# A change to a kernel

A Trainium2 kernel in raw Bass. Each change is traced through the code before it is run; then its result is given, and at the end why.

## The inputs

From the reference program:

~~~python
D_MODEL = 1024
BATCH = 1
SEQ = 512
DEPTH = 1
A_HEADS = 4
A_HEAD_DIM = 128
IDX_HEADS = 8
IDX_DIM = 64
TOPK_MAX = 256
B_HEADS = 4
B_KEY_DIM = 128
B_VAL_DIM = 128
B_CHUNK = 64
C_HEADS = 4
C_Q_RANK = 384
C_KV_RANK = 256
C_NOPE = 128
C_ROPE = 64
C_V = 128
ROPE_THETA = 10000.0
REL_BUCKETS = 32
REL_MAX_DIST = 128
D_FF = -(-8 * D_MODEL // (3 * 256)) * 256
QBLOCK = 128
EPS = 1e-6
N_BRANCH = 3
NEG_BIG = -1e30
LB_FLOOR = 1e-30
A_WIDTH = A_HEADS * A_HEAD_DIM
B_WIDTH = B_HEADS * B_VAL_DIM
C_WIDTH = C_HEADS * C_V
IN_SPLITS = (A_HEADS * A_HEAD_DIM, A_HEAD_DIM, A_HEAD_DIM,
             IDX_HEADS * IDX_DIM, IDX_DIM, IDX_HEADS,
             B_HEADS * B_KEY_DIM, B_HEADS * B_KEY_DIM,
             B_HEADS * B_VAL_DIM, B_HEADS * B_VAL_DIM,
             C_Q_RANK, C_KV_RANK, C_ROPE,
             N_BRANCH * D_MODEL)
IN_COLS = sum(IN_SPLITS)
ATTN_WIDTH = 512
N_HEADS = 8
HEAD_DIM = 64
N_KV_GROUPS = 2
HEADS_PER_GROUP = N_HEADS // N_KV_GROUPS
def setup_inputs(seed=0):
    out = dict(first_inputs(seed))
    for name, value in second_inputs(seed + 1).items():
        if name != "x":
            out[name + "_2"] = value
    return out
def setup_inputs(seed=0):
    import zlib
    import numpy as np
    out = dict(_drawn_inputs(seed))
    spreads = {}
    factors = {'mla_q_norm': 8.0,
     'mla_kv_norm': 8.0,
     'hgrn_out_norm': 8.0,
     'attn_norm': 4.16,
     'ffn_norm': 5.251,
     'final_norm': 2.828,
     'b_ada_2': 8.0,
     'norm_g_2': 8.0,
     'q_norm_g_2': 8.0,
     'k_cmp_norm_g_2': 8.0,
     'k_slc_norm_g_2': 8.0,
     'k_win_norm_g_2': 8.0,
     'cmp_pos_k_2': 8.0,
     'cmp_pos_v_2': 8.0,
     'cmp_w1_k_2': 5.345,
     'cmp_w2_k_2': 5.165,
     'ssm_a_re_2': 64.0,
     'ssm_a_im_2': 64.0,
     'ssm_log_dt_2': 64.0,
     'ssm_b_re_2': 64.0,
     'ssm_b_im_2': 64.0,
     'ssm_c_re_2': 64.0,
     'ssm_c_im_2': 64.0,
     'glu_w_2': 3.237,
     'glu_b_2': 180.244}
    for name, (base, spread) in spreads.items():
        noise = np.random.default_rng([zlib.crc32(name.encode()), seed]).standard_normal(out[name].shape)
        drawn = base * np.exp(spread * noise) if base else spread * noise
        out[name] = __import__('jax').numpy.asarray(drawn.astype(out[name].dtype))
    for name, factor in factors.items():
        out[name] = (out[name] * factor).astype(out[name].dtype)
    return out
~~~

## The kernel

This version passes the check below. Parts that the changes do not touch are left out, as marked.

~~~python
# ... lines 1 to 3 stand in the diff
from concourse import mybir
F32 = mybir.dt.float32
I32 = mybir.dt.int32
BF16 = mybir.dt.bfloat16
ALU = mybir.AluOpType
ACT = mybir.ActivationFunctionType
AX = mybir.AxisListType
P = 128
T = 512
NT = T // P
D = 1024
KD = D // P
NEG = -1e30
TAKEN = -3e38
EPS = 1e-6
CHUNK = 3072
SLOTS = 4
# ... lines 21 to 23 left out
NCMP = (T - 32) // 16 + 1
LEVELS = 7
TWO_PI = 2.0 * math.pi
ROUND = 1.5 * 2.0 ** 23
TWO_PI_IN = 6.283184
PI_IN = 3.141592
# ... lines 30 to 36 stand in the diff
    large = 16 + (np.log(dl / np.float32(16)) / np.float32(math.log(8)) * np.float32(16)).astype(np.int32)
    b = np.where(d < 16, d, np.minimum(large, 31))
    return [int(np.argmax(b >= n)) for n in range(1, 32)]
def constants():
# ... lines 41 to 58 left out
    tt = np.arange(T).reshape(NT, P).T[:, :, None]
# ... lines 60 to 63 left out
    c["misc"] = np.tile(np.array([-0.5, EPS, math.pi / 2, -LOG_FLOOR], np.float32), (P, 1))
# ... lines 65 to 71 left out
SPLITS2 = [512] + [128] * 6 + [512, 24, 512, 512]
NAMES2 = ["q", "kcr", "vcr", "ksl", "vsl", "kwn", "vwn", "za", "gbr", "u", "zs"]
AT2 = dict(zip(NAMES2, np.cumsum([0] + SPLITS2[:-1]).tolist()))
# ... lines 75 to 81 stand in the diff
        return np.concatenate([one, one])
    return np.arange(at[name] + P * i, at[name] + P * (i + 1))
def by_threes(tiles):
# ... lines 85 to 91 left out
def plan():
    out = [(f"proj1_{i}", len(c) * KD * P) for i, c in enumerate(by_threes(PROJ1))]
    out += [("rows1_av", KD * 200)]
    out += [(f"proj1b_{i}", len(c) * KD * P) for i, c in enumerate(by_threes(PROJ1B))]
    out += [(f"rows1_{n}", KD * 384) for n, _ in ROWS1B]
    out += [("qb", 3 * 768), ("kvb", 2 * 1024)]
    for j in range(8):
        out.append((f"gate_{j}", 3 * KD * P))
        if j % 2 == 0:
            out.append((f"up_{j // 2}", 2 * 3 * 4 * P))
    out += [(f"wout_{i}", len(c) * KD * P) for i, c in enumerate(by_threes(range(8)))]
    out += [(f"ff_{j}", 2 * KD * P) for j in range(NFF)]
    out += [(f"down_{j}", NFF * P) for j in range(8)]
# ... lines 105 to 112 stand in the diff
    out = np.zeros((len(plan()), P, CHUNK), np.float32)
    at = {n: i for i, (n, _) in enumerate(plan())}
    def put(name, block):
        out[at[name], :, :block.shape[1]] = block
    w = a["w_in"][0]
    for tag, tiles in (("proj1", PROJ1), ("proj1b", PROJ1B)):
        for i, c in enumerate(by_threes(tiles)):
            put(f"{tag}_{i}", np.concatenate([tiles_of(w, columns(n, k, AT1)) for n, k in c], 1))
    for n, parts in ROWS1 + ROWS1B:
        put(f"rows1_{n}", tiles_of(w, span(AT1, *parts)))
    h = np.arange(4)[:, None]
    put("qb", tiles_of(a["mla_w_qb"][0], np.concatenate([(h * 192 + np.arange(128)).ravel(), (h * 192 + 128 + np.arange(64)).ravel()])))
    put("kvb", tiles_of(a["mla_w_kvb"][0], np.concatenate([(h * 256 + np.arange(128)).ravel(), (h * 256 + 128 + np.arange(128)).ravel()])))
    for j in range(8):
        put(f"gate_{j}", np.concatenate([tiles_of(w, AT1["gate"] + D * b + P * j + np.arange(P)) for b in range(3)], 1))
        if j % 2 == 0:
            put(f"up_{j // 2}", np.concatenate([tiles_of(a[f"w_up_{b}"][0], P * (j + e) + np.arange(P)) for e in range(2) for b in "abc"], 1))
    for i, c in enumerate(by_threes(range(8))):
        put(f"wout_{i}", np.concatenate([tiles_of(a["w_out"][0], P * j + np.arange(P)) for j in c], 1))
        put(f"wout2_{i}", np.concatenate([tiles_of(a["w_out_2"][0], P * j + np.arange(P)) for j in c], 1))
    for j in range(NFF):
        put(f"ff_{j}", np.concatenate([tiles_of(a[n][0], P * j + np.arange(P)) for n in ("w_ffn_gate", "w_ffn_up")], 1))
    for j in range(8):
        put(f"down_{j}", tiles_of(a["w_ffn_down"][0], P * j + np.arange(P)))
        put(f"ada_{j}", np.concatenate([tiles_of(a["w_ada_2"][0], P * (3 * j + e) + np.arange(P)) for e in range(3)], 1))
    w2 = a["w_in_2"][0]
    for i, c in enumerate(by_threes(PROJ2)):
        put(f"proj2_{i}", np.concatenate([tiles_of(w2, columns(n, k, AT2)) for n, k in c], 1))
    for n, parts in ROWS2:
        put(f"rows2_{n}", tiles_of(w2, span(AT2, *parts)))
    for kv in "kv":
        m = a[f"cmp_w1_{kv}_2"][0].reshape(32, 64, 256).transpose(1, 0, 2).reshape(64, -1)
# ... lines 145 to 151 stand in the diff
    def col(v):
        return v.reshape(-1, P).T
    def row(v):
# ... lines 155 to 176 left out
def state_space_matrices(a):
    parts = []
    for z in ("re", "im"):
        b = a[f"ssm_b_{z}_2"][0]
        m = np.zeros((P, 4, P), np.float32)
        for g in range(32):
            ct, r = divmod(g, 8)
            m[16 * r:16 * r + 16, ct, 64 * (g % 2):64 * (g % 2) + 64] = b[g].T
        parts.append(m.reshape(P, -1))
        cc = a[f"ssm_c_{z}_2"][0]
        m = np.zeros((P, 16, 32), np.float32)
        for g in range(32):
            m[64 * (g % 2):64 * (g % 2) + 64, g // 2, 16 * (g % 2):16 * (g % 2) + 16] = cc[g].T
        parts.append(m.reshape(P, -1))
    return np.concatenate(parts, 1)
SMALL = {"g_attn": 8, "g_ffn": 8, "g_final": 8, "g_cq": 3, "g_ckv": 2, "g_ob": 1, "g_2": 8, "b_ada": 24, "c2": 8,
         "glu_b": 4, "ssm_d": 4, "rel": 16, "rel_before": 16, "g_q": 64, "g_kc": 64, "g_ks": 64, "g_kw": 64, "pos_k": 32, "w2_k": 128,
         "pos_v": 32, "w2_v": 128, "a_re": 16, "a_im": 16, "log_dt": 16}
CONST = {"ident": P, "ones": P, "causal": P, "level": (LEVELS + 1) * P, "reset": T, "time": T, "invf": 32,
         "cos2": P, "sin2": P, "cmp_neg": NT * NCMP, "cmp_ok": NT * NCMP, "least": 1, "misc": 4}
def offsets(sizes):
    at, out = 0, {}
# ... lines 199 to 202 left out
class Tally:
    def __init__(self, known):
        self.count, self.known, self.named = {}, known, {}
    def up(self, sem, name=None, by=1):
        n = self.count[sem.name] = self.count.get(sem.name, 0) + by
        if name is not None:
            assert name not in self.named, name
            self.named[name] = n
# ... lines 211 to 217 stand in the diff
        return nc.alloc_sbuf_tensor(name, [P, cols], dt)
    ring = sb("ring", SLOTS * CHUNK)
    x_sb = sb("x_sb", KD * T)
    h_sb = sb("h_sb", KD * T)
    tiles = sb("tiles", 22 * T)
    rows = sb("rows", 24 * P)
    wide = sb("wide", 5760)
    work = sb("work", 4608)
# ... lines 226 to 234 left out
    trig = sb("trig", 2 * NT * 32)
    X = x_sb[:, :].rearrange("p (k t) -> p k t", k=KD)
    H = h_sb[:, :].rearrange("p (k t) -> p k t", k=KD)
    TL = tiles[:, :].rearrange("p (k t) -> p k t", k=22)
    ROW = rows[:, 0:NT * 712].rearrange("p (n c) -> p n c", n=NT)
    coff, _ = offsets(CONST)
    soff, _ = offsets(SMALL)
    def con(name):
        a, b = coff[name]
        return cst[:, a:b]
    def sm(name):
        a, b = soff[name]
        return sml[:, a:b]
    ident, ones, causal = con("ident"), con("ones"), con("causal")
    G = [nc.alloc_psum_tensor(f"gemm{i}", [P, T], F32) for i in range(3)]
    S = [nc.alloc_psum_tensor(f"score{i}", [P, T], F32) for i in range(2)]
    U = [nc.alloc_psum_tensor(f"turn{i}", [P, T], F32) for i in range(2)]
    O = [nc.alloc_psum_tensor("sum0", [P, T], F32)]
    def part(t, a, n, **shape):
        v = t[:, a:a + n]
        return v.rearrange("p (k t) -> p k t", **shape) if shape else v
# ... lines 256 to 270 left out
    REL = [part(work, 6 * T + 8 * z, 8).bitcast(BF16) for z in range(3)]
    KEYSTEP = part(work, 6 * T + 64, P)
    def STEPS(g, cols):
        return part(work, 2 * T + g % 8 * P, P).bitcast(BF16)[:, 0:cols]
    BIAS_PARTS = [(0, (0, 1)), (0, (2, 3)), (1, (1, 2)), (1, (3,)), (2, (2, 3)), (3, (3,))]
# ... lines 276 to 281 stand in the diff
    SILU_C, MOD, GAIN2, POSB = stat[:, 192:200], stat[:, 200:224], stat[:, 224:232], stat[:, 232:240]
    R2 = part(wide, 0, NT * 1048, k=NT)
    KT2 = part(rows, 0, 4 * T, k=4)
# ... lines 285 to 290 left out
    CMP_P = part(probs, 0, 4 * NCMP)
    ATT = part(work, 0, 4 * T, k=NT)
    def K2(i):
        return part(work, 4 * T + i * T, T, k=NT)
# ... lines 295 to 304 stand in the diff
        return nc.alloc_semaphore(name)
    const_in, small_in, x_in = sem("const_in"), sem("small_in"), sem("x_in")
    slot_in = [sem(f"slot{i}_in") for i in range(SLOTS)]
    gemm_full, gemm_done = sem("gemm_full"), sem("gemm_done")
    score_full, score_done = sem("score_full"), sem("score_done")
    turn_full, turn_done = sem("turn_full"), sem("turn_done")
# ... lines 311 to 317 stand in the diff
        i = chunk_at[name]
        return ring[:, (i % SLOTS) * CHUNK:(i % SLOTS) * CHUNK + chunks[i][1]]
    block = nc.Block()
    with block:
        @block.sync
        def _(sp):
            sp.dma_start(cst[:, :], consts).then_inc(const_in, 16)
            sp.dma_start(sml[:, :], small).then_inc(small_in, 16)
            sp.dma_start(x_sb[:, :], xT).then_inc(x_in, 16)
            sp.dma_start(prow[:, :], pos_row).then_inc(small_in, 16)
# ... lines 328 to 333 stand in the diff
                sp.dma_start(ring[:, (i % SLOTS) * CHUNK:(i % SLOTS) * CHUNK + cols],
                             wstream[i, :, 0:cols]).then_inc(slot_in[i % SLOTS], 16)
            sp.wait_ge(dve_step, at("out ready"))
            sp.dma_start(outT, x_sb[:, :]).then_inc(stored, 16)
            sp.wait_ge(stored, 16)
        @block.tensor
        def _(pe):
            seen, sums = set(), [0]
            def have(name):
                if name not in seen:
                    seen.add(name)
                    i = chunk_at[name]
                    pe.wait_ge(slot_in[i % SLOTS], 16 * (i // SLOTS + 1))
                return chunk(name)
            def gemm_bank():
                n = tally.count.get("gemm_full", 0)
                if n >= 3:
                    pe.wait_ge(gemm_done, n - 2)
                return G[n % 3]
# ... lines 353 to 357 left out
            def turn_bank():
                n = tally.count.get("turn_full", 0)
                if n >= 2:
                    pe.wait_ge(turn_done, n - 1)
                return U[n % 2]
            def sum_bank():
                n = sums[0]
                sums[0] += 1
                if n >= 1:
                    pe.wait_ge(sum_done, n)
                return O[0]
            def product(out, pairs):
# ... lines 370 to 376 stand in the diff
                    for e in range(len(c)):
                        b = turn_bank() if to_turn else gemm_bank()
# ... lines 379 to 393 stand in the diff
                product(b[:, :], [(ones, src[:, k, :]) for k in range(KD)]).then_inc(gemm_full, 1)
                up(gemm_full, f"full sums {name}")
            def turn(name, blocks, ready):
                b = turn_bank()
                pe.wait_ge(*ready)
                for src, r, dst in blocks:
                    mm = pe.transpose(b[0:src.shape[1], dst:dst + r], src, ident[0:r, 0:r])
                mm.then_inc(turn_full, 1)
                up(turn_full, f"full turn {name}")
            def attention(name, heads, query, key, value, width, before, turn_o=True):
                items = [(n, h) for n in range(NT) for h in range(heads)]
                last = len(items)
                for i in range(last + 3):
                    if i < last:
                        n, h = items[i]
                        cols = (n + 1) * P
# ... lines 410 to 413 left out
                        for j, (l, r) in enumerate(pairs):
                            mm = pe.matmul(b[:, 0:cols], l, r, start=(j == 0), stop=False)
                        mm = pe.matmul(b[:, n * P:cols], ident, causal, start=False, stop=True)
                        mm.then_inc(score_full, 1)
                        up(score_full, f"full {name} score {i}")
                    if 1 <= i <= last:
# ... lines 420 to 422 left out
                        for j in range(n + 1):
                            mm = pe.transpose(b[:, j * P:(j + 1) * P],
# ... lines 425 to 575 left out
            for j in range(8):
                w = have(f"down_{j}").rearrange("p (k n) -> p k n", k=NFF)
                b = turn_bank()
                product(b[:, :], [(w[:, k, :], TL[:, k, :]) for k in range(NFF)]).then_inc(turn_full, 1)
                up(turn_full)
                tally.named[f"used down_{j}"] = tally.count["turn_full"]
            for i in range(8):
                b = gemm_bank()
                w = have(f"ada_{i}").rearrange("p (c k n) -> p c k n", c=3, k=KD)
                product(b[0:1, 0:384].rearrange("p (c n) -> p c n", c=3),
                        [(SILU_C[:, k:k + 1], w[:, :, k, :]) for k in range(KD)]).then_inc(gemm_full, 1)
                up(gemm_full, f"used ada_{i}")
            square_sums("final", H)
            for i in range(24):
                if i == 0:
                    b = turn_bank()
                    pe.wait_ge(gemm_done, at("have mod"))
                mm = pe.transpose(b[:, i:i + 1], MODROW[0:1, i * P:(i + 1) * P], ident[0:1, 0:1])
            mm.then_inc(turn_full, 1)
# ... lines 595 to 604 stand in the diff
                         for i, (lo, n) in enumerate(((0, 12), (12, 12), (24, 8)))]
                b = gemm_bank()
                pe.wait_ge(dve_step, at(f"blocks {kv}"))
                product(b[0:2 * NCMP, 0:256], [(CB[:, lo + l, :], w[:, l, :]) for w, lo, n in parts for l in range(n)])\
                    .then_inc(gemm_full, 1)
# ... lines 610 to 615 left out
            for kv in "kv":
                b = gemm_bank()
                pe.wait_ge(turn_done, at(f"hidden T {kv}"))
                w2_ = sm(f"w2_{kv}").rearrange("p (k n) -> p k n", k=2)
                for g in range(2):
                    mm = product(b[0:NCMP, 64 * g:64 * g + 64], [(HID(kv)[:, k, g * NCMP:(g + 1) * NCMP], w2_[:, k, :]) for k in range(2)])
# ... lines 622 to 631 left out
            def cmp_scores(i):
                n, e = divmod(i, 2)
                b = score_bank()
                for q_ in range(4):
                    h = 2 * q_ + e
                    r = slice(64 * e, 64 * e + 64)
                    mm = pe.matmul(b[:, q_ * NCMP:(q_ + 1) * NCMP], TL[r, 14 + h // 2, n * P:(n + 1) * P],
# ... lines 639 to 641 left out
            for i in range(8):
# ... lines 643 to 646 left out
                for q_ in range(4):
                    mm = pe.transpose(b[0:NCMP, q_ * P:(q_ + 1) * P], CMP_P[:, q_ * NCMP:(q_ + 1) * NCMP], ident)
                mm.then_inc(turn_full, 1)
# ... lines 650 to 652 left out
                pe.wait_ge(turn_done, at(f"cmp probsT {i}"))
                for q_ in range(4):
                    h = 2 * q_ + e
                    mm = pe.matmul(O[0][:, 64 * h:64 * h + 64], probsT[0:NCMP, q_ * P:(q_ + 1) * P],
                                   VCMP[0:NCMP, 64 * (h // 4):64 * (h // 4) + 64], start=True, stop=True)
                mm.then_inc(sum_full, 1)
# ... lines 659 to 661 left out
            for a_, name in enumerate(("slc", "win")):
                attention(name, 8, lambda h: [both(TL[:, 18 + h // 2, :], h)],
                          lambda h: [both(KT2[:, 2 * a_ + h // 4, :], h)],
                          lambda h, j: R2[:, j, (640 if a_ == 0 else 896) + 64 * (h // 4):(640 if a_ == 0 else 896) + 64 * (h // 4) + 64],
# ... lines 666 to 700 stand in the diff
            def step(ins, name=None, sem_=act_step):
                n = up(sem_, name)
                ins.then_inc(sem_, 1)
                act.wait_ge(sem_, n)
            drained = [0]
            def drain(fills, out, name=None, func=ACT.Identity, bias=0.0, scale=1.0, cols=T, rows_=P, src=None):
                n = drained[0]
                drained[0] += 1
                act.wait_ge(gemm_full, n + 1)
                b = G[n % 3][0:rows_, 0:cols] if src is None else src(G[n % 3])
                step(act.activation(out, b, func, bias=bias, scale=scale), name, gemm_done)
            def attention_exp(name, heads, logits=None):
                for i in range(NT * heads):
                    n, h = divmod(i, heads)
                    cols = (n + 1) * P
# ... lines 716 to 721 left out
                    step(act.activation(probs[:, i % 2 * T:i % 2 * T + cols], src, ACT.Exp,
                                        bias=stat[:, 8 + i % 2:9 + i % 2], scale=1.0,
# ... lines 724 to 793 left out
            for j in range(8):
                for b_ in range(3):
                    if j >= 1 or b_ == 0:
                        act.wait_ge(dve_step, at(f"mixed {j - 1}") if j else at("dsa done"))
                    drain(1, GATE[b_], f"gate {j} {b_}", func=ACT.Tanh, scale=0.5)
            step(act.activation(SILU_C, sm("c2"), ACT.Tanh, scale=0.5), "tanh c")
            sums_out("ffn")
            for j in range(NFF):
                if j >= 2:
                    act.wait_ge(turn_done, at(f"ff {j - 2}"))
# ... lines 804 to 807 left out
                act.wait_ge(gemm_full, k + 1)
# ... lines 809 to 811 left out
            for i in range(8):
                drain(1, MODROW[0:1, 384 * i:384 * i + 384], "have mod" if i == 7 else None, cols=384, rows_=1)
            sums_out("final")
# ... lines 815 to 825 stand in the diff
            drain(1, VCMP[0:NCMP, :], "have vcmp", cols=P, rows_=NCMP)
            act.wait_ge(dve_step, at("branch logits"))
            for z in range(3):
                step(act.activation(GB[z], GB[z], ACT.Tanh, scale=0.5), "branch gates" if z == 2 else None)
            for i in range(8):
                n, e = divmod(i, 2)
                act.wait_ge(score_full, at(f"full cmp {i}"))
                if i >= 1:
                    act.wait_ge(turn_done, at(f"cmp probsT {i - 1}"))
# ... lines 835 to 837 left out
                step(act.activation(CMP_P, CMP_P, ACT.Exp), f"cmp exp {i}")
            attention_exp("slc", 8)
            attention_exp("win", 8)
# ... lines 841 to 866 stand in the diff
                n = up(sem_, name)
                ins.then_inc(sem_, 1)
                dve.wait_ge(sem_, n)
            turned = [0]
            def rms_scale(name, gain, out, source=X, shift=None):
                a, y, z = work[:, 0:T], work[:, T:2 * T], work[:, 2 * T:3 * T]
                dve.wait_ge(gemm_done, at(f"mean {name}"))
                dve.wait_ge(act_step, at(f"root {name}"))
# ... lines 875 to 931 left out
            def tt(out, a, b, op, name=None):
                step(dve.tensor_tensor(out, a, b, op), name)
            def ts(out, a, s1, s2, o1, o2=None, name=None):
                step(dve.tensor_scalar(out, a, s1, s2, o1, *([o2] if o2 is not None else [])), name)
            def stt(out, a, s_, b, o1, o2, name=None, sem_=dve_step):
                step(dve.scalar_tensor_tensor(out=out, in0=a, scalar=s_, in1=b, op0=o1, op1=o2), name, sem_)
# ... lines 938 to 1164 left out
            for j in range(NFF):
                a, hb = part(work, j % 2 * T, T), part(work, (2 + j % 2) * T, T)
                dve.wait_ge(gemm_done, at(f"ff gate {j}"))
# ... lines 1168 to 1170 left out
                dve.wait_ge(turn_full, m + 1)
# ... lines 1172 to 1178 left out
            m = turned[0]
            turned[0] += 1
            dve.wait_ge(turn_full, m + 1)
# ... lines 1182 to 1187 stand in the diff
                if i:
                    dve.wait_ge(gemm_done, at("hidden k"))
                pos = sm(f"pos_{kv}")
# ... lines 1191 to 1199 left out
            dve.wait_ge(gemm_done, at("have vcmp"))
            kr = KCRAW[0:NCMP, :].rearrange("p (g t) -> p g t", g=2)
# ... lines 1202 to 1252 left out
            for i in range(8):
# ... lines 1254 to 1267 left out
                if e == 1:
# ... lines 1269 to 1272 left out
                    dve.wait_ge(sum_full, at(f"cmp summed {i}"))
# ... lines 1274 to 1279 left out
            dve.wait_ge(act_step, at("tanh za"))
            za4 = tiles[:, 6 * T:10 * T]
            stt(za4, part(wide, 6 * T, 4 * T), 1.0, za4, ALU.add, ALU.mult)
            for n in range(NT):
                m = turned[0]
                turned[0] += 1
                dve.wait_ge(turn_full, m + 1)
# ... lines 1287 to 1384 stand in the diff
        def _(pool):
            def step(ins, name=None):
                n = up(pool_step, name)
                ins.then_inc(pool_step, 1)
                pool.wait_ge(pool_step, n)
            pool.wait_ge(const_in, 16)
            half = con("misc")[:, 0:1]
            for name, c0, n in (("rec", 32, 16), ("cq", 48, 4), ("ckv", 52, 4), ("kc", 32, 2), ("q", 128, 32),
# ... lines 1393 to 1395 left out
                step(pool.tensor_tensor(v, v, half.broadcast_to([P, n]), ALU.pow), f"rstd {name}")
    return tally.named
# ... lines 1398 to 1404 stand in the diff
def kernel(**inputs):
    import concourse.bacc as _bacc
    from concourse.bass_utils import run_bass_kernel_spmd as _run
    a = {n: np.asarray(v) for n, v in inputs.items()}
    xT = a["x"][0].T.reshape(KD, P, T).transpose(1, 0, 2).reshape(P, -1)
# ... lines 1410 to 1416 stand in the diff
        "pos_col": np.ascontiguousarray(pos.reshape(NT, P).T),
        "pos_key": np.ascontiguousarray(np.repeat(pos.reshape(P, 4).T, 32, axis=0)),
    }
    trial = _bacc.Bacc("TRN2", target_bir_lowering=False, num_devices=1)
    known = two_blocks_kernel(trial, *declare(trial), None)
# ... lines 1422 to 1426 left out
~~~

## The check

Each version is built for the chip and then run in the instruction-level simulator with its race detector on. The run must end, and the outputs must be finite and agree with the reference within bounds. A version can fail by a data race, a semaphore race, a deadlock, NaN or inf, wrong values, a read of memory that it has not written, or a refusal by the build. The simulator fills memory that was never written with NaN and refuses most reads of bytes that still belong to an earlier tile. The race detector takes semaphore waits and drains, with what follows from them, as order. Queue order serves between TensorE's matmuls and transposes, except in the row-tile case below; on another engine it does not order a compute instruction's write after an earlier compute instruction's read, whatever the distance. It also counts as data races, when nothing orders them, two engines on one PSUM bank and 32-partition quadrant, reads included; two matmuls from different row tiles of one tiling mode into one bank and quadrant; and two Pool instructions in which different Q7 cores both read or both write the same 16 partitions, the cores being counted from each operand's start partition. A wait on an engine's compute instruction covers its earlier compute instructions. Most reads of SBUF or PSUM bytes last written under another tensor's name are refused, padding included.

## Change 1, to the kernel above

~~~diff
--- before.py
+++ after.py
@@ -1,3 +1,4 @@
+import itertools
 import math
 import numpy as np
 import concourse.bass as bass
@@ -30,7 +31,7 @@
 PI_PARTS = (6.28125, 0.00193500518798828125, 3.019915981956753e-07)
 LOG_FLOOR = math.log(1e-30)
 MLA_SCALE = 192 ** -0.5
-TURN_CHUNKS = ("up_", "ff_", "dow", "wou", "ssm")
+TURN_CHUNKS = ("up_", "ff_", "dow", "wou")
 def bucket_steps():
     d = np.arange(0, 2048)
     dl = np.maximum(d, 16).astype(np.float32)
@@ -75,7 +76,7 @@
 PROJ1 = [("iq", 0), ("iq", 1), ("iq", 2), ("iq", 3), ("ik", 0), ("bf", 0)]
 PROJ1B = ([("bf", 1), ("bf", 2), ("bf", 3)] + [("bq", i) for i in range(4)] + [("aq", i) for i in range(4)]
           + [("ak", 0)] + [("bg", i) for i in range(4)])
-PROJ2 = [("kcr", 0), ("vcr", 0)] + [("u", i) for i in range(4)] + [("za", i) for i in range(4)] + [("zs", i) for i in range(4)]
+PROJ2 = [("u", i) for i in range(4)] + [("kcr", 0), ("vcr", 0)] + [("za", i) for i in range(4)] + [("zs", i) for i in range(4)]
 def columns(name, i, at):
     if name == "ik":
         one = np.arange(at["ik"], at["ik"] + 64)
@@ -105,8 +106,8 @@
     out += [(f"ada_{i}", 3 * KD * P) for i in range(8)]
     out += [(f"proj2_{i}", len(c) * KD * P) for i, c in enumerate(by_threes(PROJ2))]
     out += [(f"rows2_{n}", KD * sum(b - a for _, a, b in parts)) for n, parts in ROWS2]
+    out += [("glu", 4 * 512)]
     out += [(f"cmp_{kv}{i}", 256 * n) for kv in "kv" for i, n in enumerate((12, 12, 8))]
-    out += [("ssm", 4 * 512), ("glu", 4 * 512)]
     out += [(f"wout2_{i}", len(c) * KD * P) for i, c in enumerate(by_threes(range(8)))]
     return out
 def weight_stream(a):
@@ -145,7 +146,6 @@
         m = np.concatenate([m, m], 0)
         for i, (lo, n) in enumerate(((0, 12), (12, 12), (24, 8))):
             put(f"cmp_{kv}{i}", m[:, lo * 256:(lo + n) * 256])
-    put("ssm", state_space_matrices(a))
     put("glu", tiles_of(a["glu_w_2"][0], np.arange(512)))
     return out
 def small_inputs(a):
@@ -211,7 +211,7 @@
         return n
     def at(self, name):
         return self.known[name] if self.known is not None else 1
-def two_blocks_kernel(nc, wstream, xT, consts, small, pos_row, pos_col, pos_key, outT, known):
+def two_blocks_kernel(nc, wstream, ssm, xT, consts, small, pos_row, pos_col, pos_key, outT, known):
     tally = Tally(known)
     up, at = tally.up, tally.at
     def sb(name, cols, dt=F32):
@@ -276,6 +276,7 @@
     LOGITS = [part(work, 4 * T, T), part(work, 5 * T, T)]
     def upto(n):
         return n * (n + 1) // 2 * P
+    SIDE = [2, 1, 1] * 5 + [2]
     MODROW = rows
     MIX = [0, 1, 2, 3, 4, 18, 19, 20]
     GATE = [part(work, (6 + b) * T, T) for b in range(3)]
@@ -295,10 +296,14 @@
     GB = [part(wide, 4712 + 32 * z, 32, k=NT) for z in range(3)]
     KCRAW = part(work, 0, P)
     GLUB = stat[:, 236:240]
-    CC = [part(rows, 0, 512, k=16), part(rows, 512, 512, k=16)]
-    def SSM(name):
-        return part(work, ["sr", "si", "zr", "zi", "t1", "t2"].index(name) * T, T)
-    TURNS, SIN, COS = [[part(wide, (2 * a + b) * T, T) for b in range(2)] for a in range(3)]
+    SSM_W = tiles[:, 14 * T:18 * T]
+    BB = [SSM_W[:, 1024 * z:1024 * z + 512].rearrange("p (c n) -> p c n", c=4) for z in range(2)]
+    CC = [SSM_W[:, 1024 * z + 512:1024 * z + 1024].rearrange("p (k t) -> p k t", k=16) for z in range(2)]
+    def SSM(name, j=0):
+        name = name + str(j % 2) if name in ("sr", "si", "sin", "cos", "br", "bi") else name
+        i = ["t1", "t2", "wr", "wi", "sr0", "sr1", "si0", "si1", "turns", "sin0", "sin1", "cos0", "cos1",
+             "br0", "br1", "bi0", "bi1"].index(name)
+        return part(work, i * T, T) if i < 9 else part(rows, (i - 9) * T, T) if i < 15 else TL[:, i + 3, :]
     SC = {n: stat[:, 240 + 16 * i:256 + 16 * i] for i, n in enumerate(
         ("dt", "turn", "hi", "lo", "rho", "t", "u", "s", "c", "h", "x", "y", "den", "kr", "ki", "v"))}
     def sem(name):
@@ -311,7 +316,7 @@
     sum_full, sum_done = sem("sum_full"), sem("sum_done")
     steps_used = sem("steps_used")
     act_step, dve_step, pool_step = sem("act_step"), sem("dve_step"), sem("pool_step")
-    stored = sem("stored")
+    ssm_in, stored = sem("ssm_in"), sem("stored")
     chunks = plan()
     chunk_at = {n: i for i, (n, _) in enumerate(chunks)}
     def chunk(name):
@@ -328,6 +333,9 @@
             sp.dma_start(pcol[:, :], pos_col).then_inc(small_in, 16)
             sp.dma_start(pkey[:, :], pos_key).then_inc(small_in, 16)
             for i, (name, cols) in enumerate(chunks):
+                if name == "proj2_0":
+                    sp.wait_ge(turn_full, at("used down_7"))
+                    sp.dma_start(SSM_W, ssm).then_inc(ssm_in, 16)
                 if i >= SLOTS:
                     last = chunks[i - SLOTS][0]
                     sp.wait_ge(turn_full if last[:3] in TURN_CHUNKS else gemm_full, at(f"used {last}"))
@@ -370,7 +378,7 @@
                 for i, (l, r) in enumerate(pairs):
                     mm = pe.matmul(out, l, r, start=(i == 0), stop=(i == len(pairs) - 1))
                 return mm
-            def feature_tiles(tag, tiles_, acts, to_turn=False):
+            def feature_units(tag, tiles_, acts, to_turn=False):
                 full = turn_full if to_turn else gemm_full
                 for i, c in enumerate(by_threes(tiles_)):
                     w = have(f"{tag}_{i}").rearrange("p (c k n) -> p c k n", c=len(c), k=KD)
@@ -379,15 +387,25 @@
                         mm = product(b[:, :], [(w[:, e, k, :], acts(k)) for k in range(KD)])
                         mm.then_inc(full, 1)
                         up(full)
-                    tally.named[f"used {tag}_{i}"] = tally.count[full.name]
-            def row_tiles(chunk_name, cols, acts, kt=KD):
+                        if e == len(c) - 1:
+                            tally.named[f"used {tag}_{i}"] = tally.count[full.name]
+                        yield
+            def row_units(chunk_name, cols, acts, kt=KD):
                 w = have(chunk_name).rearrange("p (k n) -> p k n", k=kt)
                 for n in range(NT):
                     b = gemm_bank()
                     mm = product(b[:, 0:cols], [(acts[:, k, n * P:(n + 1) * P], w[:, k, :]) for k in range(kt)])
                     mm.then_inc(gemm_full, 1)
                     up(gemm_full, f"full {chunk_name} {n}")
-                tally.named[f"used {chunk_name}"] = tally.count["gemm_full"]
+                    if n == NT - 1:
+                        tally.named[f"used {chunk_name}"] = tally.count["gemm_full"]
+                    yield
+            def feature_tiles(*a, **k):
+                for _ in feature_units(*a, **k):
+                    pass
+            def row_tiles(*a, **k):
+                for _ in row_units(*a, **k):
+                    pass
             def square_sums(name, src):
                 pe.wait_ge(dve_step, at(f"squares {name}"))
                 b = gemm_bank()
@@ -595,10 +613,42 @@
             up(turn_full)
             square_sums("block2", H)
             pe.wait_ge(dve_step, at("normed block2"))
-            feature_tiles("proj2", PROJ2, lambda k: H[:, k, :])
-            row_tiles("rows2_q0", 384, H)
-            row_tiles("rows2_q1", 384, H)
-            row_tiles("rows2_w", 280, H)
+            units = itertools.chain(feature_units("proj2", PROJ2, lambda k: H[:, k, :]), row_units("rows2_q0", 384, H),
+                                    row_units("rows2_q1", 384, H), row_units("rows2_w", 280, H))
+            for _ in range(4):
+                next(units)
+            pe.wait_ge(ssm_in, 16)
+            for j in range(17):
+                if j < 16:
+                    if j == 0:
+                        pe.wait_ge(gemm_done, at("have u"))
+                    r = slice(32 * (j % 4), 32 * (j % 4) + 32)
+                    for z in range(2):
+                        b = gemm_bank()
+                        pe.matmul(b[:, :], BB[z][r, j // 4, :], TL[r, 2 + j // 4, :], start=True, stop=True)\
+                            .then_inc(gemm_full, 1)
+                        up(gemm_full)
+                    for _ in range(SIDE[j]):
+                        next(units)
+                if j >= 1:
+                    i = j - 1
+                    if i % 4 == 0:
+                        b = sum_bank()
+                    pe.wait_ge(dve_step, at(f"states {i}"))
+                    q_ = slice(32 * (i % 4), 32 * (i % 4) + 32)
+                    pe.matmul(O[0][q_, :], CC[0][:, i, :], SSM("sr", i), start=True, stop=False)
+                    mm = pe.matmul(O[0][q_, :], CC[1][:, i, :], SSM("si", i), start=False, stop=True)
+                    mm.then_inc(sum_full, 1)
+                    up(sum_full, f"full y {i}")
+            for _ in units:
+                pass
+            w = have("glu").rearrange("p (k n) -> p k n", k=4)
+            pe.wait_ge(act_step, at("y gelu"))
+            for j in range(4):
+                b = gemm_bank()
+                product(b[:, :], [(w[:, k, j * P:(j + 1) * P], TL[:, 2 + k, :]) for k in range(4)]).then_inc(gemm_full, 1)
+                up(gemm_full)
+            tally.named["used glu"] = tally.count["gemm_full"]
             pe.wait_ge(gemm_done, at("have zs"))
             for kv, tile in (("k", 0), ("v", 1)):
                 parts = [(have(f"cmp_{kv}{i}").rearrange("p (l n) -> p l n", n=256), lo, n)
@@ -666,35 +716,8 @@
                           64, lambda n: None, turn_o=False)
             for n in range(NT):
                 turn(f"attn {n}", [(ATT[:, n, j * P:(j + 1) * P], P, j * P) for j in range(4)], (sum_done, at("win o 3")))
-            wssm = have("ssm")
-            B = [wssm[:, 0:512].rearrange("p (c n) -> p c n", c=4), wssm[:, 1024:1536].rearrange("p (c n) -> p c n", c=4)]
-            for j in range(17):
-                if j < 16:
-                    r = slice(32 * (j % 4), 32 * (j % 4) + 32)
-                    for z in range(2):
-                        b = turn_bank()
-                        mm = pe.matmul(b[:, :], B[z][r, j // 4, :], TL[r, 2 + j // 4, :], start=True, stop=True)
-                        mm.then_inc(turn_full, 1)
-                        up(turn_full, f"full bu {j} {z}")
-                if j >= 1:
-                    i = j - 1
-                    if i % 4 == 0:
-                        b = sum_bank()
-                    pe.wait_ge(dve_step, at(f"states {i}"))
-                    q_ = slice(32 * (i % 4), 32 * (i % 4) + 32)
-                    pe.matmul(O[0][q_, :], CC[0][:, i, :], SSM("sr"), start=True, stop=False)
-                    mm = pe.matmul(O[0][q_, :], CC[1][:, i, :], SSM("si"), start=False, stop=True)
-                    mm.then_inc(sum_full, 1)
-                    up(sum_full, f"full y {i}")
-            tally.named["used ssm"] = tally.named["full bu 15 1"]
-            w = have("glu").rearrange("p (k n) -> p k n", k=4)
-            pe.wait_ge(act_step, at("y gelu"))
-            for j in range(4):
-                b = gemm_bank()
-                product(b[:, :], [(w[:, k, j * P:(j + 1) * P], TL[:, 2 + k, :]) for k in range(4)]).then_inc(gemm_full, 1)
-                up(gemm_full)
-            tally.named["used glu"] = tally.count["gemm_full"]
             pe.wait_ge(dve_step, at("ssm out"))
+            pe.wait_ge(turn_done, at("attn T 3"))
             feature_tiles("wout2", range(8), lambda k: TL[:, 6 + k, :], to_turn=True)
         @block.scalar
         def _(act):
@@ -815,11 +838,43 @@
             sums_out("block2")
             scale2 = {"za": 0.5, "zs": 0.25}
             dest2 = {"kcr": 0, "vcr": 1, "u": 2, "za": 6, "zs": 10}
-            for n, i in PROJ2:
-                drain(1, TL[:, dest2[n] + i, :], "have zs" if (n, i) == ("zs", 3) else None, scale=scale2.get(n, 1.0))
-            for a_, c_ in ((0, 384), (384, 384), (768, 280)):
-                for n in range(NT):
-                    drain(1, R2[:, n, a_:a_ + c_], "have rows2" if (a_, n) == (768, NT - 1) else None, cols=c_)
+            def drains2():
+                for n, i in PROJ2:
+                    drain(1, TL[:, dest2[n] + i, :], f"have {n}" if i == 3 else f"have {n} {i}", scale=scale2.get(n, 1.0))
+                    yield
+                for a_, c_ in ((0, 384), (384, 384), (768, 280)):
+                    for n in range(NT):
+                        drain(1, R2[:, n, a_:a_ + c_], "have rows2" if (a_, n) == (768, NT - 1) else None, cols=c_)
+                        yield
+            units = drains2()
+            step(act.activation(SC["dt"], sm("log_dt"), ACT.Exp), "dt")
+            act.wait_ge(dve_step, at("ssm turn"))
+            step(act.activation(SC["rho"], SC["rho"], ACT.Exp), "rho")
+            step(act.activation(SC["s"], SC["turn"], ACT.Sin, scale=TWO_PI_IN))
+            step(act.activation(SC["h"], SC["turn"], ACT.Sin, scale=TWO_PI_IN / 2))
+            step(act.activation(SC["c"], SC["turn"], ACT.Abs))
+            step(act.activation(SC["c"], SC["c"], ACT.Sin, scale=-TWO_PI_IN, bias=con("misc")[:, 2:3]), "ssm trig")
+            for _ in range(4):
+                next(units)
+            for j in range(16):
+                act.wait_ge(dve_step, at(f"phases {j}"))
+                if j >= 2:
+                    act.wait_ge(dve_step, at(f"states {j - 2}"))
+                step(act.activation(SSM("sin", j), SSM("turns"), ACT.Sin, scale=TWO_PI_IN))
+                step(act.activation(SSM("turns"), SSM("turns"), ACT.Abs))
+                step(act.activation(SSM("cos", j), SSM("turns"), ACT.Sin, scale=-TWO_PI_IN, bias=con("misc")[:, 2:3]), f"waves {j}")
+                drain(1, SSM("br", j))
+                drain(1, SSM("bi", j), f"bu {j}")
+                for _ in range(SIDE[j]):
+                    next(units)
+            for _ in units:
+                pass
+            act.wait_ge(sum_done, at("y 3"))
+            step(act.activation(tiles[:, 2 * T:6 * T], tiles[:, 2 * T:6 * T], ACT.Gelu_apprx_tanh), "y gelu")
+            step(act.activation(part(work, 0, 4 * T), tiles[:, 10 * T:14 * T], ACT.Tanh, scale=2.0), "tanh zs")
+            for j in range(4):
+                drain(1, part(work, (4 + j) * T, T), f"glu {j}", func=ACT.Tanh, scale=0.5, bias=GLUB[:, j:j + 1])
+            act.wait_ge(dve_step, at("ssm out"))
             for kv in "kv":
                 drain(1, HROW(kv)[0:2 * NCMP, :], f"hidden {kv}", func=ACT.Gelu_apprx_tanh, cols=256, rows_=2 * NCMP)
             drain(1, KCRAW[0:NCMP, :], "have kc", cols=P, rows_=NCMP)
@@ -841,26 +896,6 @@
             act.wait_ge(dve_step, at("gates free"))
             w2t = part(wide, 6 * T, 4 * T)
             step(act.activation(w2t, tiles[:, 6 * T:10 * T], ACT.Tanh), "tanh za")
-            act.wait_ge(small_in, 64)
-            step(act.activation(SC["dt"], sm("log_dt"), ACT.Exp), "dt")
-            act.wait_ge(dve_step, at("ssm turn"))
-            step(act.activation(SC["rho"], SC["rho"], ACT.Exp), "rho")
-            step(act.activation(SC["s"], SC["turn"], ACT.Sin, scale=TWO_PI_IN))
-            step(act.activation(SC["h"], SC["turn"], ACT.Sin, scale=TWO_PI_IN / 2))
-            step(act.activation(SC["c"], SC["turn"], ACT.Abs))
-            step(act.activation(SC["c"], SC["c"], ACT.Sin, scale=-TWO_PI_IN, bias=con("misc")[:, 2:3]), "ssm trig")
-            for j in range(16):
-                act.wait_ge(dve_step, at(f"phases {j}"))
-                if j >= 2:
-                    act.wait_ge(dve_step, at(f"states {j - 2}"))
-                step(act.activation(SIN[j % 2], TURNS[j % 2], ACT.Sin, scale=TWO_PI_IN))
-                step(act.activation(TURNS[j % 2], TURNS[j % 2], ACT.Abs))
-                step(act.activation(COS[j % 2], TURNS[j % 2], ACT.Sin, scale=-TWO_PI_IN, bias=con("misc")[:, 2:3]), f"waves {j}")
-            act.wait_ge(sum_done, at("y 3"))
-            step(act.activation(tiles[:, 2 * T:6 * T], tiles[:, 2 * T:6 * T], ACT.Gelu_apprx_tanh), "y gelu")
-            step(act.activation(part(wide, 0, 4 * T), tiles[:, 10 * T:14 * T], ACT.Tanh, scale=2.0), "tanh zs")
-            for j in range(4):
-                drain(1, part(wide, (4 + j) * T, T), f"glu {j}", func=ACT.Tanh, scale=0.5, bias=GLUB[:, j:j + 1])
         @block.vector
         def _(dve):
             def step(ins, name=None, sem_=dve_step):
@@ -1182,6 +1217,94 @@
             step(dve.tensor_tensor(MOD, U[m % 2][:, 0:24], sm("b_ada"), ALU.add), None, turn_done)
             stt(GAIN2, MOD[:, 8:16], 1.0, sm("g_2"), ALU.add, ALU.mult)
             rms_scale("block2", lambda k: GAIN2[:, k:k + 1], H, shift=lambda k: MOD[:, k:k + 1])
+            c = SC
+            dve.wait_ge(act_step, at("dt"))
+            tt(c["t"], sm("a_im"), c["dt"], ALU.mult)
+            ts(c["t"], c["t"], 1.0 / TWO_PI, None, ALU.mult)
+            ts(c["u"], c["t"], ROUND, None, ALU.add)
+            ts(c["u"], c["u"], ROUND, None, ALU.subtract)
+            tt(c["turn"], c["t"], c["u"], ALU.subtract)
+            ts(c["u"], c["turn"], 384.0, None, ALU.add)
+            ts(c["hi"], c["u"], 384.0, None, ALU.subtract)
+            tt(c["lo"], c["turn"], c["hi"], ALU.subtract)
+            tt(c["rho"], sm("a_re"), c["dt"], ALU.mult, "ssm turn")
+            dve.wait_ge(act_step, at("ssm trig"))
+            ts(c["t"], c["rho"], 1.0, None, ALU.subtract)
+            tt(c["x"], c["t"], c["c"], ALU.mult)
+            tt(c["u"], c["h"], c["h"], ALU.mult)
+            stt(c["x"], c["u"], -2.0, c["x"], ALU.mult, ALU.add)
+            tt(c["y"], c["rho"], c["s"], ALU.mult)
+            tt(c["t"], sm("a_re"), sm("a_re"), ALU.mult)
+            tt(c["u"], sm("a_im"), sm("a_im"), ALU.mult)
+            tt(c["den"], c["t"], c["u"], ALU.add)
+            step(dve.reciprocal(c["den"], c["den"]))
+            tt(c["t"], c["x"], sm("a_re"), ALU.mult)
+            tt(c["u"], c["y"], sm("a_im"), ALU.mult)
+            tt(c["t"], c["t"], c["u"], ALU.add)
+            tt(c["kr"], c["t"], c["den"], ALU.mult)
+            tt(c["t"], c["y"], sm("a_re"), ALU.mult)
+            tt(c["u"], c["x"], sm("a_im"), ALU.mult)
+            tt(c["t"], c["t"], c["u"], ALU.subtract)
+            tt(c["ki"], c["t"], c["den"], ALU.mult)
+            dve.wait_ge(ssm_in, 16)
+            kr_, ki_ = [c[n].unsqueeze(2).broadcast_to([P, 16, 32]) for n in ("kr", "ki")]
+            t1, t2 = [SSM(n).rearrange("p (k t) -> p k t", k=16) for n in ("t1", "t2")]
+            tt(t1, CC[1], ki_, ALU.mult)
+            tt(t2, CC[0], ki_, ALU.mult)
+            tt(CC[0], CC[0], kr_, ALU.mult)
+            tt(CC[0], CC[0], t1, ALU.subtract)
+            tt(CC[1], CC[1], kr_, ALU.mult)
+            tt(CC[1], CC[1], t2, ALU.add)
+            ts(CC[1], CC[1], -1.0, None, ALU.mult)
+            def phases(j):
+                hi, lo = c["hi"][:, j:j + 1], c["lo"][:, j:j + 1]
+                r, t1, t2 = SSM("turns"), SSM("t1"), SSM("t2")
+                ts(t1, con("time"), hi, None, ALU.mult)
+                ts(t2, t1, ROUND, None, ALU.add)
+                ts(t2, t2, ROUND, None, ALU.subtract)
+                tt(t1, t1, t2, ALU.subtract)
+                stt(t1, con("time"), lo, t1, ALU.mult, ALU.add)
+                ts(r, t1, 0.5, -0.5, ALU.min, ALU.max, name=f"phases {j}")
+            def drain_y(ct):
+                dve.wait_ge(sum_full, at(f"full y {4 * ct + 3}"))
+                stt(TL[:, 2 + ct, :], TL[:, 2 + ct, :], sm("ssm_d")[:, ct:ct + 1], O[0][:, :], ALU.mult, ALU.add,
+                    f"y {ct}", sum_done)
+            phases(0)
+            for j in range(16):
+                s_, c_ = SSM("sin", j), SSM("cos", j)
+                dve.wait_ge(act_step, at(f"waves {j}"))
+                if j + 1 < 16:
+                    phases(j + 1)
+                dve.wait_ge(gemm_done, at(f"bu {j}"))
+                t1, t2, wr, wi, br, bi_, sr, si = [SSM(n, j) for n in ("t1", "t2", "wr", "wi", "br", "bi", "sr", "si")]
+                tt(wr, br, c_, ALU.mult)
+                tt(t1, bi_, s_, ALU.mult)
+                tt(wr, wr, t1, ALU.add)
+                tt(t2, br, s_, ALU.mult)
+                tt(wi, bi_, c_, ALU.mult)
+                tt(wi, wi, t2, ALU.subtract)
+                rho = c["rho"][:, j:j + 1].broadcast_to([P, T])
+                step(dve.tensor_tensor_scan(br, rho, wr, 0.0, ALU.mult, ALU.add))
+                step(dve.tensor_tensor_scan(bi_, rho, wi, 0.0, ALU.mult, ALU.add))
+                if j >= 2:
+                    dve.wait_ge(sum_full, at(f"full y {j - 2}"))
+                tt(sr, br, c_, ALU.mult)
+                tt(t1, bi_, s_, ALU.mult)
+                tt(sr, sr, t1, ALU.subtract)
+                tt(si, br, s_, ALU.mult)
+                tt(t2, bi_, c_, ALU.mult)
+                tt(si, si, t2, ALU.add, f"states {j}")
+                if j % 4 == 0 and j:
+                    drain_y(j // 4 - 1)
+            drain_y(3)
+            dve.wait_ge(act_step, at("tanh zs"))
+            zs4 = tiles[:, 10 * T:14 * T]
+            stt(zs4, part(work, 0, 4 * T), 1.0, zs4, ALU.add, ALU.mult)
+            tt(zs4, zs4, tiles[:, 2 * T:6 * T], ALU.mult)
+            for j in range(4):
+                dve.wait_ge(gemm_done, at(f"glu {j}"))
+                stt(TL[:, 10 + j, :], part(work, (4 + j) * T, T), 1.0, TL[:, 10 + j, :], ALU.add, ALU.mult,
+                    "ssm out" if j == 3 else None)
             dve.wait_ge(gemm_done, at("have zs"))
             step(dve.memset(CB, 0.0))
             for i, kv in enumerate("kv"):
@@ -1287,98 +1410,6 @@
                 v = TL[:, 6:10, n * P:(n + 1) * P]
                 step(dve.tensor_tensor(v, U[m % 2][:, :].rearrange("p (j t) -> p j t", j=4), v, ALU.mult),
                      f"attn T {n}", turn_done)
-            c = SC
-            dve.wait_ge(act_step, at("dt"))
-            tt(c["t"], sm("a_im"), c["dt"], ALU.mult)
-            ts(c["t"], c["t"], 1.0 / TWO_PI, None, ALU.mult)
-            ts(c["u"], c["t"], ROUND, None, ALU.add)
-            ts(c["u"], c["u"], ROUND, None, ALU.subtract)
-            tt(c["turn"], c["t"], c["u"], ALU.subtract)
-            ts(c["u"], c["turn"], 384.0, None, ALU.add)
-            ts(c["hi"], c["u"], 384.0, None, ALU.subtract)
-            tt(c["lo"], c["turn"], c["hi"], ALU.subtract)
-            tt(c["rho"], sm("a_re"), c["dt"], ALU.mult, "ssm turn")
-            dve.wait_ge(act_step, at("ssm trig"))
-            ts(c["t"], c["rho"], 1.0, None, ALU.subtract)
-            tt(c["x"], c["t"], c["c"], ALU.mult)
-            tt(c["u"], c["h"], c["h"], ALU.mult)
-            stt(c["x"], c["u"], -2.0, c["x"], ALU.mult, ALU.add)
-            tt(c["y"], c["rho"], c["s"], ALU.mult)
-            tt(c["t"], sm("a_re"), sm("a_re"), ALU.mult)
-            tt(c["u"], sm("a_im"), sm("a_im"), ALU.mult)
-            tt(c["den"], c["t"], c["u"], ALU.add)
-            step(dve.reciprocal(c["den"], c["den"]))
-            tt(c["t"], c["x"], sm("a_re"), ALU.mult)
-            tt(c["u"], c["y"], sm("a_im"), ALU.mult)
-            tt(c["t"], c["t"], c["u"], ALU.add)
-            tt(c["kr"], c["t"], c["den"], ALU.mult)
-            tt(c["t"], c["y"], sm("a_re"), ALU.mult)
-            tt(c["u"], c["x"], sm("a_im"), ALU.mult)
-            tt(c["t"], c["t"], c["u"], ALU.subtract)
-            tt(c["ki"], c["t"], c["den"], ALU.mult)
-            i_ = chunk_at["ssm"]
-            dve.wait_ge(slot_in[i_ % SLOTS], 16 * (i_ // SLOTS + 1))
-            wssm = chunk("ssm")
-            cr, ci = [wssm[:, 512 + 1024 * z:1024 + 1024 * z].rearrange("p (k t) -> p k t", k=16) for z in range(2)]
-            kr_, ki_ = [c[n].unsqueeze(2).broadcast_to([P, 16, 32]) for n in ("kr", "ki")]
-            tmp = part(work, 4 * T, T, k=16)
-            tt(CC[0], cr, kr_, ALU.mult)
-            tt(tmp, ci, ki_, ALU.mult)
-            tt(CC[0], CC[0], tmp, ALU.subtract)
-            tt(CC[1], cr, ki_, ALU.mult)
-            tt(tmp, ci, kr_, ALU.mult)
-            tt(CC[1], CC[1], tmp, ALU.add)
-            ts(CC[1], CC[1], -1.0, None, ALU.mult)
-            def phases(j):
-                hi, lo = c["hi"][:, j:j + 1], c["lo"][:, j:j + 1]
-                r, t1, t2 = TURNS[j % 2], SSM("t1"), SSM("t2")
-                ts(t1, con("time"), hi, None, ALU.mult)
-                ts(t2, t1, ROUND, None, ALU.add)
-                ts(t2, t2, ROUND, None, ALU.subtract)
-                tt(t1, t1, t2, ALU.subtract)
-                stt(t1, con("time"), lo, t1, ALU.mult, ALU.add)
-                ts(r, t1, 0.5, -0.5, ALU.min, ALU.max, name=f"phases {j}")
-            phases(0)
-            for j in range(16):
-                if j + 1 < 16:
-                    phases(j + 1)
-                s_, c_ = SIN[j % 2], COS[j % 2]
-                dve.wait_ge(act_step, at(f"waves {j}"))
-                m = turned[0]
-                turned[0] += 2
-                dve.wait_ge(turn_full, m + 2)
-                br, bi_ = U[m % 2][:, :], U[(m + 1) % 2][:, :]
-                t1, t2, zr, zi, sr, si = [SSM(n) for n in ("t1", "t2", "zr", "zi", "sr", "si")]
-                if j:
-                    dve.wait_ge(sum_full, at(f"full y {j - 1}"))
-                tt(sr, br, c_, ALU.mult)
-                tt(t1, bi_, s_, ALU.mult)
-                tt(sr, sr, t1, ALU.add)
-                step(dve.tensor_tensor(t2, br, s_, ALU.mult), None, turn_done)
-                step(dve.tensor_tensor(si, bi_, c_, ALU.mult), None, turn_done)
-                tt(si, si, t2, ALU.subtract)
-                rho = c["rho"][:, j:j + 1].broadcast_to([P, T])
-                step(dve.tensor_tensor_scan(zr, rho, sr, 0.0, ALU.mult, ALU.add))
-                step(dve.tensor_tensor_scan(zi, rho, si, 0.0, ALU.mult, ALU.add))
-                tt(sr, zr, c_, ALU.mult)
-                tt(t1, zi, s_, ALU.mult)
-                tt(sr, sr, t1, ALU.subtract)
-                tt(si, zr, s_, ALU.mult)
-                tt(t2, zi, c_, ALU.mult)
-                tt(si, si, t2, ALU.add, f"states {j}")
-                if j % 4 == 3:
-                    ct = j // 4
-                    dve.wait_ge(sum_full, at(f"full y {j}"))
-                    stt(TL[:, 2 + ct, :], TL[:, 2 + ct, :], sm("ssm_d")[:, ct:ct + 1], O[0][:, :], ALU.mult, ALU.add,
-                        f"y {ct}", sum_done)
-            dve.wait_ge(act_step, at("tanh zs"))
-            zs4 = tiles[:, 10 * T:14 * T]
-            stt(zs4, part(wide, 0, 4 * T), 1.0, zs4, ALU.add, ALU.mult)
-            tt(zs4, zs4, tiles[:, 2 * T:6 * T], ALU.mult)
-            for j in range(4):
-                dve.wait_ge(gemm_done, at(f"glu {j}"))
-                stt(TL[:, 10 + j, :], part(wide, (4 + j) * T, T), 1.0, TL[:, 10 + j, :], ALU.add, ALU.mult,
-                    "ssm out" if j == 3 else None)
             add_to_x(lambda j: MOD[:, 16 + j:17 + j])
             step(dve.memset(stat[:, 60:61], 0.0), "out ready")
         @block.gpsimd
@@ -1398,7 +1429,7 @@
 def declare(nc):
     def din(name, shape, dt=F32):
         return nc.dram_tensor(name, shape, dt, kind="ExternalInput").ap()
-    return [din("wstream", (len(plan()), P, CHUNK)), din("xT", (P, KD * T)), din("consts", (P, sum(CONST.values()))),
+    return [din("wstream", (len(plan()), P, CHUNK)), din("ssm", (P, 4 * T)), din("xT", (P, KD * T)), din("consts", (P, sum(CONST.values()))),
             din("small", (P, sum(SMALL.values()))), din("pos_row", (P, T), I32), din("pos_col", (P, NT), I32),
             din("pos_key", (P, P), I32),
             nc.dram_tensor("outT", (P, KD * T), F32, kind="ExternalOutput").ap()]
@@ -1410,7 +1441,7 @@
     pos = a["positions"][0].astype(np.int32)
     c, s = constants(), small_inputs(a)
     arrays = {
-        "wstream": weight_stream(a), "xT": np.ascontiguousarray(xT),
+        "wstream": weight_stream(a), "ssm": state_space_matrices(a), "xT": np.ascontiguousarray(xT),
         "consts": np.ascontiguousarray(np.concatenate([c[n] for n in CONST], 1)),
         "small": np.ascontiguousarray(np.concatenate([s[n] for n in SMALL], 1)),
         "pos_row": np.ascontiguousarray(np.broadcast_to(pos, (P, T))),
~~~

### Trace

1. Hunks in order.
- `itertools` import. "ssm" leaves `TURN_CHUNKS`, `plan()` and `weight_stream`, and becomes its own DRAM input.
- `PROJ2` puts the u tiles first. The chunk "glu" moves before the cmp chunks.
- `SIDE`; `SSM_W` in tiles 14..17; `BB`, `CC`; `SSM(name, j)` over work, rows and TL 18, 19.
- Semaphore `ssm_in` and an SP DMA before proj2_0.
- PE: generators; the state-space loop and glu move before cmp; bu products go to gemm banks; a wait on "attn T 3" before wout2.
- ACT: `drains2`, with waves, bu drains, gelu, tanh zs and glu moved early; a wait on "ssm out".
- DVE: the state-space section moves before `memset(CB)`, with a single `turns` buffer and `drain_y` delayed.
- `declare` and `arrays` gain "ssm".

2. Shapes. `work` has 4608 = 9·512 columns, and indices 0..8 (t1 to turns) fill it exactly. `rows` has 3072 = 6·512, and indices 9..14 (sin0 to br1) fill it. Indices 15 and 16 give TL 18 and 19, of 22. Each half of the ssm input has 4·128 + 16·32 = 1024 columns, 2048 = 4T in all. `BB` at 0 and 1024 and `CC` at 512 and 1536 match that. `declare` puts "ssm" second, as the new signature does. All views are in bounds.

3. Does the DMA into tiles 14..17 hit live data? D_FF = 2816, so NFF = 22 and the down products read TL 0..21. SP runs `sp.wait_ge(turn_full, at("used down_7"))` first, and that increment is on the last down product, which covers PE's earlier reads and, through PE, the writes it waited for. drains2 writes only TL 0..13 and bi TL 18, 19. Both consumers, PE and DVE, wait `ssm_in` ≥ 16, the full count of its only DMA. The Trainium skill's page on DMA says only the full 16 means all data landed, and that holds here.

4. Stream order. `plan()` gives proj2_0..4, rows2_*, glu, cmp, wout2; PE consumes in that order. Glu's slot needs "used proj2_4", named at its last product. The chunk four after glu waits "used glu" on gemm_full, which PE names that way. With "ssm" gone from `TURN_CHUNKS`, no chunk waits on the wrong semaphore.

5. Do fills and drains stay in step? Units: 14 projection tiles + 12 row tiles = 26. Four go first, and `SIDE` sums to 5·4 + 2 = 22. PE at j = 0: bu z0, bu z1, 2 units; ACT: br, bi, 2 units. j = 7 (SIDE 1): three fills, three drains. j = 15: 2 + 2. The later `for _ in units` loops find none left. Then four glu on both sides, then hidden k. The counter `n % 3` picks the same bank on both engines.

6. Turn banks: PE drops 32 `turn_bank()` calls and DVE drops `turned[0] += 2` for 16 trips, 32 also. Parity and counts for the later turns remain matched.

7. Row tiles. bu uses K = 32 slices at partitions 32·(j%4), so neighbouring fills come from different row tiles and write all four quadrants. Could two hit one bank unordered? Each takes a fresh `gemm_bank()`, and reuse of a bank waits `gemm_done` n − 2, the drain of the fill three back. Queue order is not relied on. y products have K = 128 and 32-partition outputs; `start=True` clears one bank × quadrant only, per the Trainium skill's PSUM page, so the four i of one group do not disturb each other.

8. The single `turns` buffer. DVE at j = 0 waits "waves 0", then `phases(1)` overwrites turns. ACT's last read of turns is the cos activation that carries "waves 0". ACT's Abs at j = 1 waits "phases 1". The former double buffer is replaced by that moved wait.

9. Doubled buffers. ACT writes sin, cos, br, bi of j after "states j-2", DVE's last read of that parity. DVE writes sr, si of j after "full y j-2", PE's last read. br is complete for DVE at "bu j", which follows both drains. The scans read wr, wi and write br, bi, so no operand overlaps. At j = 15: states 13 and full y 13, both reachable.

10. Cycle search. PE trip 4 fills four banks, needing ACT trip 4, which needs phases 4 (DVE trip 3) and states 2. DVE trip 4 finishes states 4, then `drain_y(0)` waits full y 3, issued in PE trip 4 after states 3. PE trip 5 calls `sum_bank()` for y 4 and waits for y 0's sum_done, given by DVE at the end of trip 4. DVE trip 6 needs full y 4, which PE trip 5 supplies. At the end `drain_y(3)` needs full y 15, issued at PE j = 16 after states 15. At the start, ACT gives "dt" after sums_out, DVE gives "ssm turn" after rms_scale, and ACT drains u after "ssm trig"; PE's fourth fill only waits for that. No cycle appears.

11. Old contents. ACT's sin goes over MODROW in rows. DVE's MOD read waited `turn_full` after PE's transposes, and phases 0 follows it. DVE's CC temporaries in work follow its own rms_scale. TL 2..5: `y ct` overwrites u after bu 4ct+3 was drained, as DVE waited "bu j".

12. Tail. ACT waits "y 3". By then DVE has finished with t1..wi and PE with sr, si (full y 15), so tanh zs into work 0..3T and glu into 4T..7T are ordered. PE's glu waits "y gelu". DVE waits "tanh zs" and each "glu j". ACT waits "ssm out" before HROW and KCRAW, closing the read of work 0 by DVE. PE's final waits are "ssm out" and "attn T 3"; the second replaces order that the old position gave for TL 6..9.

13. Sum bank: y now takes four `sum_bank()` uses before cmp and gives four `sum_done`. The printed cmp wait is by name, so it shifts with the count.

14. The math. CC0 = cr·kr − ci·ki and CC1 = −(ci·kr + cr·ki), with both products by ki saved before the in-place writes. wr, wi, sr and si carry the old formulas. Values stay equal.

15. Removed `act.wait_ge(small_in, 64)` before "dt". ACT already reads `sm("c2")` earlier, and it has passed sums_out, behind DVE's work with gains from `sml`. The first wait itself is in left-out lines, though that chain orders the DMA if DVE waits 64.

16. `GLUB` (stat 236..239) is now read much earlier, and it overlaps `POSB` (232..239). Its write is in lines left out. If it stood among the cmp steps, glu would read too early. No printed line shows that; this stays open. Uniqueness of new names such as "have u" is equally unseen.

17. Weighing: every printed hazard closes. The riskiest new access is phases(j+1) writing the single turns buffer, closed by `dve.wait_ge(act_step, at(f"waves {j}"))` ahead of it. The residual risk is GLUB's unseen writer. The forecast is a pass.

Verdict before the run: it passes the check (chance of passing: 77 in 100).

### Result

The version passed the check.

## Why change 1 passed

A near version failed with a data race:

~~~text
RaceCondition: Single-core race (core 0)
WRITE(tiles) without proper synchronization with prior op READ(tiles) which is PE instruction #3815, but this WRITE is only synchronized with PE instructions through #3814.
Prior Instruction I-5246 :  PE Matmult wait:S[turn_done]>=255 out=[dt.float32@turn0_set:[[512, 128], [1, 512]]] in=[dt.float32@tiles_set+3072:[[11264, 128], [1, 512]], dt.float32@ring_set+6144:[[12288, 128], [1, 128]]] start_tensor_calc=True stop_tensor_calc=False tile_size=(128, 128) tile_position=(0, 0) 
[cut]
~~~

From that version to this one:

~~~diff
--- before.py
+++ after.py
@@ -718,4 +718,5 @@
                 turn(f"attn {n}", [(ATT[:, n, j * P:(j + 1) * P], P, j * P) for j in range(4)], (sum_done, at("win o 3")))
             pe.wait_ge(dve_step, at("ssm out"))
+            pe.wait_ge(turn_done, at("attn T 3"))
             feature_tiles("wout2", range(8), lambda k: TL[:, 6 + k, :], to_turn=True)
         @block.scalar
~~~

The change most easily breaks at the read of TL 6..9 by the block-2 output products. DVE multiplies the transposed attention into `v = TL[:, 6:10, n * P:(n + 1) * P]` as "attn T n", and `feature_tiles("wout2", ...)` reads `TL[:, 6 + k, :]`.

Before the change, "ssm out" came after "attn T 3" in DVE's waited steps, so PE's wait on it covered both. Now it comes before attention. The added `pe.wait_ge(turn_done, at("attn T 3"))` restores the order.

The near version differs only in that line. Its message names a PE Matmult reading `tiles_set+3072`, which is 6·512, so TL 6 with k = 0, into turn0 with `wait:S[turn_done]>=255`. `turn_bank()` waits for n − 1, so n = 256 fills came before. Bank reuse therefore guarantees only the second-last attention drain, "attn T 2". The WRITE is not identified further; it is likely "attn T 3", whose increment would be the 256th.

The rule comes from the message: a write must be synchronized with the other engine's earlier read. From the code, the two-bank scheme leaves the newest drain unwaited.

On a chip. No chip run of this version is shown, and a pass in the simulator leaves that open.

The trace in hindsight. The forecast was right. Step 12 decided it: it names the wait on "attn T 3" as replacing the order of the old position for TL 6..9. Step 17 ranked the single turns buffer as riskier, whereas the near version shows the TL 6..9 access failing; the line cited for turns does close that one.

Step 10 is false in "PE trip 4 fills four banks": `SIDE[4]` is 1, so trip 4 makes 2 + 1 = 3 fills, and with three banks these wait only for drains of ACT trip 3, not of trip 4 as the step says. The cycle search does not depend on it, since the step assumed the stricter need.

Step 7 is loose in "neighbouring fills come from different row tiles": the two bu fills of one j use the same slice `r`, and `SIDE` puts at least one full-height unit between the fills of successive j. Its conclusion rests on the bank wait and holds.

Step 16 left GLUB's writer open and step 15 rested on an unseen wait for `small_in`. The pass settles both for the simulator, along with the uniqueness of the new names.

To carry over. When a section moves earlier on a producing engine, check each wait on its last step for other writes it used to cover. With two banks in rotation, a bank-reuse wait does not cover the newest drain.
